# Reordering the paired first-two-chunk matmuls of the output projections on the tensor engine, with the last attention heads' work interleaved by explicit position

A Trainium2 kernel in raw Bass, reviewed for correctness before it was run.

## The reference

~~~python
import math
import jax, jax.numpy as jnp
from jax import lax
import numpy as np
D_MODEL = 2048
BATCH = 1
SEQ = 256
DEPTH = 2
N_MIXERS = 2
RMS_EPS = 1e-6
LN_EPS = 1e-5
CONV_WIDTH = 31
DA_HEADS = 8
DA_HEAD_DIM = D_MODEL // (2 * DA_HEADS)
DA_V_DIM = 2 * DA_HEAD_DIM
ROPE_THETA = 500000.0
ROT_DIM = DA_HEAD_DIM // 4
Q_BLOCK = 128
D_FF = 5504
FFN_CONV_WIDTH = 3
N_CONF = (DEPTH + 1) // 2
N_ATTN = DEPTH // 2
kernel_name = "hybrid_conformer_diffattn_convffn"
def rms_norm(x, g):
    xf = x.astype(jnp.float32)
    y = xf * lax.rsqrt(jnp.mean(xf * xf, axis=-1, keepdims=True) + RMS_EPS)
    return y.astype(x.dtype) * g
def layer_norm(x, g, b):
    xf = x.astype(jnp.float32)
    mu = jnp.mean(xf, axis=-1, keepdims=True)
    var = jnp.mean(jnp.square(xf - mu), axis=-1, keepdims=True)
    y = (xf - mu) * lax.rsqrt(var + LN_EPS)
    return y.astype(x.dtype) * g + b
def causal_dwconv(x, w, b):
    k = w.shape[0]
    c = x.shape[-1]
    y = lax.conv_general_dilated(
        x, w[:, None, :].astype(x.dtype), window_strides=(1,),
        padding=[(k - 1, 0)], dimension_numbers=("NWC", "WIO", "NWC"),
        feature_group_count=c)
    return y + b
def partial_rope(x, positions):
    half = ROT_DIM // 2
    inv_freq = ROPE_THETA ** (-jnp.arange(half, dtype=jnp.float32) / half)
    ang = positions.astype(jnp.float32)[..., None] * inv_freq
    cos = jnp.cos(ang)[:, :, None, :]
    sin = jnp.sin(ang)[:, :, None, :]
    xr = x[..., :ROT_DIM].astype(jnp.float32)
    x1, x2 = xr[..., :half], xr[..., half:]
    rot = jnp.concatenate([x1 * cos - x2 * sin, x2 * cos + x1 * sin], axis=-1)
    return jnp.concatenate([rot.astype(x.dtype), x[..., ROT_DIM:]], axis=-1)
def conformer_conv(x, w_in, b_in, dw, dw_b, ln_g, ln_b, w_out, b_out):
    h = x @ w_in + b_in
    a, gate = jnp.split(h, 2, axis=-1)
    h = a * jax.nn.sigmoid(gate)
    h = causal_dwconv(h, dw, dw_b)
    h = jax.nn.silu(layer_norm(h, ln_g, ln_b))
    return h @ w_out + b_out
def diff_attention(x, positions, w_qkv, lq1, lk1, lq2, lk2, subln_g, w_o, layer_idx):
    b, s, _ = x.shape
    qkv = x @ w_qkv
    q, k, v = jnp.split(qkv, [2 * DA_HEADS * DA_HEAD_DIM, 4 * DA_HEADS * DA_HEAD_DIM], axis=-1)
    q = q.reshape(b, s, 2 * DA_HEADS, DA_HEAD_DIM)
    k = k.reshape(b, s, 2 * DA_HEADS, DA_HEAD_DIM)
    v = v.reshape(b, s, DA_HEADS, DA_V_DIM)
    q = partial_rope(q, positions) * (DA_HEAD_DIM ** -0.5)
    k = partial_rope(k, positions)
    lam_init = 0.8 - 0.6 * math.exp(-0.3 * layer_idx)
    lam = (jnp.exp(jnp.sum(lq1.astype(jnp.float32) * lk1.astype(jnp.float32)))
           - jnp.exp(jnp.sum(lq2.astype(jnp.float32) * lk2.astype(jnp.float32)))
           + lam_init)
    n_blk = s // Q_BLOCK
    q_blocks = q.reshape(b, n_blk, Q_BLOCK, 2 * DA_HEADS, DA_HEAD_DIM).transpose(1, 0, 2, 3, 4)
    key_idx = jnp.arange(s)
    neg = jnp.finfo(jnp.float32).min
    def one_block(args):
        qi, blk = args
        sc = jnp.einsum("bqhd,bkhd->bhqk", qi, k).astype(jnp.float32)
        q_idx = blk * Q_BLOCK + jnp.arange(Q_BLOCK)
        mask = key_idx[None, :] <= q_idx[:, None]
        sc = jnp.where(mask, sc, neg)
        p = jax.nn.softmax(sc, axis=-1).reshape(b, DA_HEADS, 2, Q_BLOCK, s)
        a = p[:, :, 0] - lam * p[:, :, 1]
        return jnp.einsum("bhqk,bkhe->bqhe", a.astype(v.dtype), v)
    o = lax.map(one_block, (q_blocks, jnp.arange(n_blk)))
    o = o.transpose(1, 0, 2, 3, 4).reshape(b, s, DA_HEADS, DA_V_DIM)
    o = rms_norm(o, subln_g) * (1.0 - lam_init)
    return o.reshape(b, s, DA_HEADS * DA_V_DIM) @ w_o
def conv_ffn(x, w_gate, w_up, dw, dw_b, w_down):
    g = causal_dwconv(x @ w_gate, dw, dw_b)
    return (jax.nn.silu(g) * (x @ w_up)) @ w_down
def setup_inputs(seed: int = 0) -> dict:
    key = jax.random.key(seed)
    ks = jax.random.split(key, 32)
    f32 = jnp.float32
    D, F = D_MODEL, D_FF
    def nrm(k, shape, scale):
        return jax.random.normal(k, shape, f32) * scale
    x = jax.random.normal(ks[0], (BATCH, SEQ, D), f32)
    positions = jnp.broadcast_to(jnp.arange(SEQ, dtype=jnp.int32)[None, :], (BATCH, SEQ))
    return {
        "x": x,
        "positions": positions,
        "norm_mix": 1.0 + nrm(ks[1], (DEPTH, D), 0.01),
        "norm_ffn": 1.0 + nrm(ks[2], (DEPTH, D), 0.01),
        "norm_final": 1.0 + nrm(ks[3], (D,), 0.01),
        "conv_w_in": nrm(ks[4], (N_CONF, D, 2 * D), D ** -0.5),
        "conv_b_in": nrm(ks[5], (N_CONF, 2 * D), 0.01),
        "conv_dw": nrm(ks[6], (N_CONF, CONV_WIDTH, D), CONV_WIDTH ** -0.5),
        "conv_dw_b": nrm(ks[7], (N_CONF, D), 0.01),
        "conv_ln_g": 1.0 + nrm(ks[8], (N_CONF, D), 0.01),
        "conv_ln_b": nrm(ks[9], (N_CONF, D), 0.01),
        "conv_w_out": nrm(ks[10], (N_CONF, D, D), D ** -0.5),
        "conv_b_out": nrm(ks[11], (N_CONF, D), 0.01),
        "attn_w_qkv": nrm(ks[12], (N_ATTN, D, 2 * DA_HEADS * DA_HEAD_DIM * 2 + DA_HEADS * DA_V_DIM), D ** -0.5),
        "attn_lq1": nrm(ks[13], (N_ATTN, DA_HEAD_DIM), 0.1),
        "attn_lk1": nrm(ks[14], (N_ATTN, DA_HEAD_DIM), 0.1),
        "attn_lq2": nrm(ks[15], (N_ATTN, DA_HEAD_DIM), 0.1),
        "attn_lk2": nrm(ks[16], (N_ATTN, DA_HEAD_DIM), 0.1),
        "attn_subln_g": 1.0 + nrm(ks[17], (N_ATTN, DA_V_DIM), 0.01),
        "attn_w_o": nrm(ks[18], (N_ATTN, DA_HEADS * DA_V_DIM, D), (DA_HEADS * DA_V_DIM) ** -0.5),
        "ffn_w_gate": nrm(ks[19], (DEPTH, D, F), D ** -0.5),
        "ffn_w_up": nrm(ks[20], (DEPTH, D, F), D ** -0.5),
        "ffn_dw": nrm(ks[21], (DEPTH, FFN_CONV_WIDTH, F), FFN_CONV_WIDTH ** -0.5),
        "ffn_dw_b": nrm(ks[22], (DEPTH, F), 0.01),
        "ffn_w_down": nrm(ks[23], (DEPTH, F, D), F ** -0.5),
    }
def reference(x, positions, norm_mix, norm_ffn, norm_final,
              conv_w_in, conv_b_in, conv_dw, conv_dw_b, conv_ln_g, conv_ln_b,
              conv_w_out, conv_b_out,
              attn_w_qkv, attn_lq1, attn_lk1, attn_lq2, attn_lk2, attn_subln_g, attn_w_o,
              ffn_w_gate, ffn_w_up, ffn_dw, ffn_dw_b, ffn_w_down):
    for i in range(DEPTH):
        h = rms_norm(x, norm_mix[i])
        j = i // N_MIXERS
        if i % N_MIXERS == 0:
            mix = conformer_conv(h, conv_w_in[j], conv_b_in[j], conv_dw[j], conv_dw_b[j],
                                 conv_ln_g[j], conv_ln_b[j], conv_w_out[j], conv_b_out[j])
        else:
            mix = diff_attention(h, positions, attn_w_qkv[j], attn_lq1[j], attn_lk1[j],
                                 attn_lq2[j], attn_lk2[j], attn_subln_g[j], attn_w_o[j], i)
        x = x + mix
        h = rms_norm(x, norm_ffn[i])
        x = x + conv_ffn(h, ffn_w_gate[i], ffn_w_up[i], ffn_dw[i], ffn_dw_b[i], ffn_w_down[i])
    return rms_norm(x, norm_final)
_drawn_inputs = setup_inputs
def setup_inputs(seed=0):
    import zlib
    import numpy as np
    out = dict(_drawn_inputs(seed))
    spreads = {}
    factors = {'norm_mix': 5.653,
     'norm_ffn': 6.009,
     'norm_final': 34.613,
     'conv_b_in': 5.719,
     'conv_ln_g': 5.95,
     'conv_ln_b': 5.543,
     'conv_b_out': 9.286,
     'attn_lq1': 64.0,
     'attn_lk1': 51.52,
     'attn_subln_g': 64.0,
     'ffn_dw_b': 8.0,
     'conv_dw_b': 6.0,
     'attn_lq2': 5.556,
     'attn_lk2': 6.058}
    for name, (base, spread) in spreads.items():
        noise = np.random.default_rng([zlib.crc32(name.encode()), seed]).standard_normal(out[name].shape)
        drawn = base * np.exp(spread * noise) if base else spread * noise
        out[name] = __import__('jax').numpy.asarray(drawn.astype(out[name].dtype))
    for name, factor in factors.items():
        out[name] = (out[name] * factor).astype(out[name].dtype)
    return out
~~~

## The kernel before

This version passed the check below.

Parts that the change does not touch are left out, as marked.

~~~python
from contextlib import ExitStack
import numpy as np
import concourse.bass as bass
from concourse import mybir
P = 128
F32 = mybir.dt.float32
F32R = mybir.dt.float32r
I32 = mybir.dt.int32
ALU = mybir.AluOpType
ACT = mybir.ActivationFunctionType
AX = mybir.AxisListType
HEADS = 8
ROPE_THETA = 500000.0
RMS_EPS = 1e-6
LN_EPS = 1e-5
LAMBDA_INIT = 0.8 - 0.6 * float(np.exp(-0.3))
X_PARTS = 4
STAGES = 4
PIECES = 4
BANKS = 4
BLOCK_TILES = 16
PI_INT = int("3243F6A8885A308D313198A2E03707344A4093822299F31D0082EFA98EC4E6C89", 16)
# ... lines 23 to 33 left out
class Steps:
# ... lines 35 to 46 left out
    def value(self, k):
        return self.base + self.i * self.per + k
    def wait(self, k=None):
        self.engine.wait_ge(self.sem, self.value(self.k if k is None else k))
def trunk(nc, x_in, positions, norm_mix, norm_ffn, norm_final, conv_w_in, conv_b_in, conv_dw, conv_dw_b,
          conv_ln_g, conv_ln_b, conv_w_out, conv_b_out, attn_w_qkv, attn_lq1, attn_lk1, attn_lq2, attn_lk2,
          attn_subln_g, attn_w_o, ffn_w_gate, ffn_w_up, ffn_dw, ffn_dw_b, ffn_w_down, rope_rows, out):
    _, T, D = x_in.shape
    F = ffn_w_gate.shape[2]
    TAPS = conv_dw.shape[1]
    FTAPS = ffn_dw.shape[1]
    KD, KF, TB = D // P, F // P, T // P
    PAD, FPAD = TAPS - 1, FTAPS - 1
    SCALE = float(P) ** -0.5
    ROT = 32
    assert T == 256 and TB == 2 and KD == 16 and D == HEADS * 2 * P and F % P == 0 and KF % 2 == 1
    DOWN = [min(BLOCK_TILES, KF - k) for k in range(0, KF, BLOCK_TILES)]
    ND = len(DOWN)
    assert ND == 3
    B, C = {}, {}
# ... lines 67 to 72 left out
    PE_TAPS = TAPS // 2
    AHEAD = TAPS - 4
    CONSTS = 6
# ... lines 76 to 79 left out
    GATE = {"up0": 0, "up1": KF}
    ACTED = {"up0": KD, "up1": KD + KF}
    BATCH = 4
# ... lines 83 to 87 left out
    SQ = {name: n * KD for n, name in enumerate(["input", "conv_out", "down0", "wo", "down1"])}
    SQA = {name: 2 + n * (KD + 1) for n, name in enumerate(SQ)}
    STAT = {name: n for n, name in enumerate(SQ)}
    with ExitStack() as ctx:
        def sb(name, shape, dt=F32, stack=ctx):
            return stack.enter_context(nc.sbuf_tensor("sb_" + name, shape, dt))
        def sem(name):
            return ctx.enter_context(nc.semaphore(name))
# ... lines 96 to 177 left out
        acc = ctx.enter_context(nc.psum_tensor("acc", [P, BANKS, 2 * T], F32))
        aux = ctx.enter_context(nc.psum_tensor("aux", [P, 4, 2 * T], F32))
# ... lines 180 to 213 left out
        def _(sp):
            def load(i, n, view, k0, tiles, chunk, before="split"):
                per, first = n
                if before == "split":
                    sp.wait_ge(lo_ready, 2 * per * i + 2 * (first - STAGES) + 2 - SPLIT0)
                elif before == "used":
                    sp.wait_ge(pieces_done, 2 * per * i + 2 * (first - STAGES) + 2)
                slot = first % STAGES
                sp.dma_start(stage[:, slot, 0:tiles * P].rearrange("p (k n) -> p k n", n=P),
# ... lines 223 to 289 left out
        def _(pool):
# ... lines 291 to 302 left out
            MAGIC = 1.5 * 2.0 ** 23
            PIECE_COUNT, SCALES = 5, (18, 9, 0)
# ... lines 305 to 323 left out
            own.wait()
            nc.gpsimd.tensor_scalar(quot[:, :], ang[:, :], -1.0, None, ALU.mult).then_inc(angle_ready, 1)
            own.done()
        @block.scalar
        def _(act):
# ... lines 329 to 337 left out
            def hi(i, n, h, tiles=BLOCK_TILES, free=True):
# ... lines 339 to 342 left out
                if free:
                    act.wait_ge(pieces_done, 2 * per * i + 2 * first + h + 1 - PIECES)
                nc.scalar.activation(w_hi[:, (2 * first + h) % PIECES, 0:size],
                                     stage[:, first % STAGES, off:off + size], ACT.Copy).then_inc(hi_ready, 1)
            def copy_corr(i, base_block, block_n, chunk_n, corr_n):
                act.wait_ge(pieces_done, 2 * 4 * i + 2 * (base_block + block_n) + 2)
                nc.scalar.activation(corr[:, chunk_n % BANKS, :], acc[:, chunk_n % BANKS, T:2 * T],
                                     ACT.Copy).then_inc(corr_ready, 1)
            def operand(i, dst, src, scale, oper):
                nc.scalar.activation(dst, src, ACT.Copy, scale=scale).then_inc(operand_hi, 1)
            def rms_root(n):
# ... lines 354 to 358 left out
            with act.Fori(0, KD // BANKS) as i:
                for j in range(BANKS):
                    c = BANKS * i + j
                    act.wait_ge(x_kept, BANKS * i + j + 1)
                    nc.scalar.activation(x_op[:, c, :], resid[:, c, :], ACT.Copy,
                                         scale=par_d[:, bass.ds(c, 1)]).then_inc(x_scaled, 1)
# ... lines 365 to 374 left out
            def conv_in_turn(i, first):
                for e in range(2):
                    if not first:
                        dev_square(2 * i + e - 2, e)
                    elif e == 0:
                        rms_root(STAT["input"])
                    act.wait_ge(evacuated, 4 * i + 2 * e + 1 + BANKS)
                    nc.scalar.activation(acted[:, e, :], scaled[:, 0, :], ACT.Sigmoid,
                                         bias=par_d[:, bass.ds(6 * KD + 2 * i + e, 1)]).then_inc(gate_acted, 1)
# ... lines 384 to 402 left out
            for b in range(KD // BATCH):
                act.wait_ge(ln_scaled, b + 1)
                for c in range(BATCH * b, BATCH * (b + 1)):
                    nc.scalar.activation(conv[:, c, :], conv[:, c, :], ACT.Silu,
                                         bias=par_c[:, 2 * KD + c:2 * KD + c + 1],
                                         scale=par_c[:, KD + c:KD + c + 1]).then_inc(ln_silu, 1)
                act.wait_ge(ln_silu, BATCH * (b + 1))
                nc.scalar.activation(conv_op[:, BATCH * b:BATCH * (b + 1), 0:T], conv[:, BATCH * b:BATCH * (b + 1), :],
                                     ACT.Copy).then_inc(operand_hi, 1)
            def residual_chunk(i, chunk, m, gain, sq, last, j):
                act.wait_ge(evacuated, 4 * i + chunk + 1 + BANKS)
                act.wait_ge(sq_added, sq + 4 * i + j - 1)
                scale = par_d[:, bass.ds(gain * KD + m, 1)]
# ... lines 416 to 452 left out
            def hidden_high(i, name, e):
                act.wait_ge(value_ready, GATE[name] + 2 * i + e + 1)
                operand(i, hidden[:, 2 * i + e, 0:T], acted[:, e, :], 1.0, 0)
            def up_turn(i, name, layer, first=None, pairs=2):
                for e in range(pairs):
                    n = B[name] + 2 * e
# ... lines 459 to 571 left out
        def _(dve):
            own = Steps(dve, dve_step)
            def lo(i, n, h, tiles=BLOCK_TILES):
                per, first = n
                size, off = pieces_of(tiles)[h] * P, h * pieces_of(tiles)[0] * P
                dve.wait_ge(hi_ready, 2 * per * i + 2 * first + h + 1 - SPLIT0)
                slot = (2 * first + h) % PIECES
                nc.vector.tensor_tensor(w_lo[:, slot, 0:size], stage[:, first % STAGES, off:off + size],
                                        w_hi[:, slot, 0:size].bitcast(F32), ALU.subtract).then_inc(lo_ready, 1)
            def chunk_sum(dst, i, chunk_n, corr_n):
                dve.wait_ge(corr_ready, 4 * i + corr_n + 1)
                nc.vector.tensor_tensor(dst, acc[:, chunk_n % BANKS, 0:T], corr[:, chunk_n % BANKS, :],
                                        ALU.add).then_inc(evacuated, 1)
                dve.wait_ge(evacuated, 4 * i + chunk_n + 1 + BANKS)
            def low_part(dst, src, scale, count):
                dve.wait_ge(operand_hi, count)
# ... lines 588 to 590 left out
            def add_square(i, per, count, slot, sq):
                dve.wait_ge(squared, per * i + count)
                dve.wait_ge(sq_added, sq)
                nc.vector.tensor_tensor(sq_sum[:, :], sq_sum[:, :], square[:, slot, :],
                                        ALU.add).then_inc(sq_added, 1)
            def rms(n):
                dve.wait_ge(root_ready, n + 1)
# ... lines 598 to 600 left out
            for e in range(2):
                nc.vector.memset(gate_in[:, e, 0:FPAD], 0.0).then_inc(evacuated, 1)
                nc.vector.memset(glu[:, e, 0:PAD], 0.0).then_inc(dev_added, 1)
            nc.vector.memset(const[:, 0:1], RMS_EPS).then_inc(evacuated, 1)
            nc.vector.memset(const[:, 1:2], LN_EPS).then_inc(evacuated, 1)
            nc.vector.memset(const[:, 2:3], float(np.pi / 2)).then_inc(sq_added, 1)
            nc.vector.memset(sq_sum[:, :], 0.0).then_inc(sq_added, 1)
# ... lines 608 to 611 left out
            with dve.Fori(0, KD // BANKS) as i:
                for j in range(BANKS):
                    dve.wait_ge(x_turned, BANKS * i + j + 1)
                    nc.vector.tensor_copy(resid[:, BANKS * i + j, :], aux[:, j, 0:T]).then_inc(x_kept, 1)
            with dve.Fori(0, KD // 2) as i:
                for j in range(2):
# ... lines 618 to 621 left out
            own.wait()
            nc.vector.tensor_reduce(lam_sum[:, :], lam_prod[:, :, :], AX.X, ALU.add).then_inc(lam_summed, 1)
            dve.wait_ge(lam_exped, 1)
            own.mark(nc.vector.tensor_tensor(lam_neg[:, :], lam_exp[:, 1:2], lam_exp[:, 0:1], ALU.subtract))
# ... lines 626 to 628 left out
            def scale_chunk(i, e):
                for g in range(2):
                    dve.wait_ge(pieces_done, 2 * 4 * i + 2 * (2 * e + g) + 2)
                    nc.vector.tensor_tensor(scaled[:, g, :], acc[:, 2 * e + g, 0:T], rms_t[:, :],
                                            ALU.mult).then_inc(evacuated, 1)
            def gated(i, e):
                c = 2 * i + e
                dve.wait_ge(gate_acted, 2 * i + e + 1)
                dve.wait_ge(evacuated, 4 * i + 2 * e + 2 + BANKS)
                return nc.vector.scalar_tensor_tensor(
                    out=glu[:, e, PAD:PAD + T], in0=scaled[:, 1, :], scalar=par_d[:, bass.ds(5 * KD + c, 1)],
# ... lines 640 to 688 left out
            for c in range(2):
                nc.vector.tensor_tensor(conv[:, c, :], conv[:, c, :], neg_shift[:, :], ALU.add).then_inc(deviated, 1)
            own.done()
            dve.wait_ge(angle_ready, 1)
# ... lines 693 to 706 left out
            dve.wait_ge(last_taps, 1)
            nc.vector.tensor_tensor(conv[:, KD - 1, :], aux[:, 1, 0:T], part[:, 0, :], ALU.add).then_inc(deviated, 1)
            own.done()
            def batch(b):
# ... lines 711 to 732 left out
            def norm_low(b):
                dve.wait_ge(operand_hi, OPER["norm"] + b + 1)
                nc.vector.tensor_tensor(conv_op[:, batch(b), T:2 * T], conv[:, batch(b), :],
                                        conv_op[:, batch(b), 0:T].bitcast(F32), ALU.subtract).then_inc(operand_ready, 1)
            less_mean(0)
            dve.wait_ge(ln_root, 1)
# ... lines 739 to 757 left out
            def residual_chunk(i, blocks_per_turn, block_n, chunk_n, m, bias):
                bank = chunk_n % BANKS
                dve.wait_ge(pieces_done, 2 * blocks_per_turn * i + 2 * block_n + 2)
                own.mark(nc.vector.scalar_tensor_tensor(out=summed[:, 0, :], in0=acc[:, bank, T:2 * T], scalar=bias,
                                                        in1=resid[:, m, :], op0=ALU.add, op1=ALU.add))
                own.wait()
                nc.vector.tensor_tensor(resid[:, m, :], acc[:, bank, 0:T], summed[:, 0, :],
                                        ALU.add).then_inc(evacuated, 1)
                dve.wait_ge(evacuated, 4 * i + chunk_n + 1 + BANKS)
            def next_operand(i, name, j, m, gain, last):
                if not last:
# ... lines 769 to 803 left out
            def hidden_low(i, name, e):
                low_part(hidden[:, 2 * i + e, :], acted[:, e, :], 1.0, OPER[name] + 2 * i + e + 1)
            def up_turn(i, name, layer, first=None, pairs=2):
                for e in range(pairs):
                    n = B[name] + 2 * e
# ... lines 809 to 811 left out
                    nc.vector.tensor_tensor(summed[:, 0, :], acc[:, (C[name] + 2 * e) % BANKS, 0:T],
                                            corr[:, (C[name] + 2 * e) % BANKS, :], ALU.add).then_inc(evacuated, 1)
                    if first is not None and e == 0:
                        rms(STAT[first])
# ... lines 816 to 818 left out
                    elif first is None:
                        hidden_low(i - 1, name, 1)
                    dve.wait_ge(evacuated, 4 * i + C[name] + 2 * e + 1 + BANKS)
                    own.mark(nc.vector.tensor_tensor(gate_in[:, e, FPAD:FPAD + T], summed[:, 0, :], rms_t[:, :],
                                                     ALU.mult))
# ... lines 824 to 840 left out
                    nc.vector.tensor_tensor(summed[:, 1, :], acc[:, (C[name] + 2 * e + 1) % BANKS, 0:T],
                                            corr[:, (C[name] + 2 * e + 1) % BANKS, :],
                                            ALU.add).then_inc(evacuated, 1)
                    lo(i, (4, n + 3), 1)
                    dve.wait_ge(evacuated, 4 * i + C[name] + 2 * e + 2 + BANKS)
                    own.mark(nc.vector.tensor_tensor(summed[:, 1, :], summed[:, 1, :], rms_t[:, :], ALU.mult))
                    dve.wait_ge(gate_acted, ACTED[name] + 2 * i + e + 1)
# ... lines 848 to 850 left out
            def up(name, layer, before):
# ... lines 852 to 862 left out
                hidden_low(KF // 2, name, 0)
            out_projection("conv_out", 2, lambda m: par_c[:, bass.ds(3 * KD + m, 1)])
            up("up0", 0, "conv_out")
            down("down0", 1, False)
            def tables():
# ... lines 868 to 874 left out
            def maxima(i):
                dve.wait_ge(scored, i)
                for e in range(2):
                    own.mark(nc.vector.tensor_tensor(score[:, e, :], aux[:, e, 0:3 * P],
                                                     mask[:, :, :].rearrange("p b k -> p (b k)"), ALU.add))
                masked = own.k
                for e in range(2):
# ... lines 882 to 884 left out
                own.wait()
                nc.vector.tensor_scalar(biases[:, :], maxes[:, :], -SCALE, None, ALU.mult).then_inc(biased, 1)
            def combine(i):
                dve.wait_ge(exped, 4 * i)
                own.mark(nc.vector.reciprocal(recips[:, :], sums[:, :]))
                own.wait()
                own.mark(nc.vector.tensor_scalar(lam_rec[:, :], recips[:, 2:4], lam_neg[:, 0:1], None, ALU.mult))
                own.wait()
                for b, (lo_, up_) in enumerate(((0, P), (P, 3 * P))):
                    own.mark(nc.vector.tensor_scalar(negl[:, lo_:up_], expo[:, 1, lo_:up_], lam_rec[:, b:b + 1], None,
                                                     ALU.mult))
                scaled_2 = own.k
                for b, (lo_, up_) in enumerate(((0, P), (P, 3 * P))):
                    own.wait(scaled_2 - 1 + b)
                    ins = nc.vector.scalar_tensor_tensor(out=probs[:, lo_:up_], in0=expo[:, 0, lo_:up_],
                                                         scalar=recips[:, b:b + 1], in1=negl[:, lo_:up_],
                                                         op0=ALU.mult, op1=ALU.add)
                ins.then_inc(prob_ready, 1)
            def qk_turn(i, before):
                for j in range(4):
# ... lines 905 to 907 left out
                    if j == 0 and before:
                        maxima(i)
                    elif j == 0:
                        rms(STAT["down0"])
                        tables()
# ... lines 913 to 918 left out
                    nc.vector.tensor_tensor(qk_t[0:ROT, j, :], qk_t[0:ROT, j, :], rot[:, 1, :],
                                            ALU.add).then_inc(qk_ready, 1)
                    if j == 1 and before:
                        combine(i)
            MAXIMA, COMBINE = 2 + 4, 2 + 2
# ... lines 924 to 930 left out
            def o_sums(i, e):
                dve.wait_ge(o_squared, 2 * i + e + 1)
                nc.vector.tensor_tensor(o_sum[:, e, :], o_sq[:, e, 0:T], o_sq[:, e, T:2 * T],
                                        ALU.add).then_inc(o_summed, 1)
            def o_scale(i, e):
                dve.wait_ge(o_root, 2 * i + e + 1)
# ... lines 937 to 942 left out
            def heads_lo(i, e):
                dve.wait_ge(o_normed, 2 * i + e + 1)
                for v in range(2):
                    low_part(heads_op[:, 4 * i + 2 * e + v, :], o_n[:, e, v * T:(v + 1) * T], subln[:, v:v + 1],
                             OPER["attn"] + 4 * i + 2 * e + v + 1)
            def v_turn(i, first):
                for j in range(4):
# ... lines 950 to 954 left out
                    if first and j == 0:
                        maxima(HEADS)
                    elif first and j == 1:
                        combine(HEADS)
                    elif j == 0:
                        o_sums(i - 1, 0)
                    elif j == 1:
                        o_scale(i - 1, 0)
                        o_sums(i - 1, 1)
                    elif j == 2 and not first:
                        o_scale(i - 1, 1)
                    elif j == 3 and not first:
                        heads_lo(i - 1, 0)
                        heads_lo(i - 1, 1)
# ... lines 969 to 983 left out
            own.done()
            out_projection("wo", 3, lambda m: 0.0)
            up("up1", 1, "wo")
            down("down1", 4, True)
            dve.wait_ge(row_root, 1)
# ... lines 989 to 991 left out
            for h in range(2):
                rows = out_rows[:, 0, h * D // 2:(h + 1) * D // 2]
                nc.vector.tensor_scalar(rows, rows, row_rms[:, 0:1], None, ALU.mult).then_inc(row_scaled[0], 1)
        @block.tensor
        def _(pe):
            def block_mm(i, blocks_per_turn, block_n, chunk_n, operand, k0, tiles, first, last, arrivals=(),
                         halfway=None):
                bank = chunk_n % BANKS
                if first:
                    pe.wait_ge(evacuated, 4 * i + chunk_n + 1)
                k = 0
                for h, size in enumerate(pieces_of(tiles)):
                    pe.wait_ge(lo_ready, 2 * blocks_per_turn * i + 2 * block_n + h + 1 - SPLIT0)
                    slot = (2 * block_n + h) % PIECES
                    if h == 1 and halfway:
                        halfway()
                    for q in range(size):
                        for tile, count in arrivals:
                            if tile == k:
                                pe.wait_ge(operand_ready, count)
                        ins = products(bank, slot, q, operand, k0 + k, first and k == 0, last and k == tiles - 1)
                        k += 1
                    ins.then_inc(pieces_done, 1)
            def products(bank, slot, q, operand, k, begin, end):
                nc.tensor.matmul(acc[:, bank, :], w_hi[:, slot, q * P:(q + 1) * P], operand[:, k, :],
                                 start=begin, stop=end, skip_group_check=True)
                return nc.tensor.matmul(acc[:, bank, T:2 * T], w_lo[:, slot, q * P:(q + 1) * P],
                                        operand[:, k, 0:T], start=False, stop=end, skip_group_check=True)
            def stat(n, sq):
                pe.wait_ge(sq_added, sq)
                nc.tensor.matmul(aux[:, 3, T:2 * T], ones[:, :], sq_sum[:, :], start=True,
                                 stop=True).then_inc(stat_ready, 1)
            def turn_rows(bank, at, src, rows):
                return nc.tensor.transpose(aux[:, bank, at:at + rows], src, ident[0:rows, 0:rows])
            pe.wait_ge(consts_ready, CONSTS)
            pe.wait_ge(par_d_loaded, 16 * 4)
            nc.tensor.transpose(acc[:, 0, 0:7 * KD], rows_d[:, :], ident[0:7 * KD, 0:7 * KD]).then_inc(par_turned, 1)
            for c in range(KD):
                if c % (KD // X_PARTS) == 0:
                    pe.wait_ge(x_loaded[c // (KD // X_PARTS)], 16)
                if c >= BANKS:
                    pe.wait_ge(x_kept, c + 1 - BANKS)
                for b in range(TB):
                    ins = nc.tensor.transpose(aux[:, c % BANKS, b * P:(b + 1) * P],
                                              x_rows[:, b, c * P:(c + 1) * P], ident[:, :])
                ins.then_inc(x_turned, 1)
            def block_f32(i, n, arriving):
                pe.wait_ge(evacuated, 4 * i + n + 1)
                pe.wait_ge(landed[n % STAGES], 16 * (i + 1))
                for k in range(KD):
# ... lines 1042 to 1045 left out
                    if k in (KD // 2 - 1, KD - 1):
                        ins.then_inc(pieces_done, 1)
            def dev_stats(c, j, begin, end):
                pe.wait_ge(deviated, c + 1)
                nc.tensor.matmul(aux[:, 3, 0:T], ones[:, :], conv[:, c, :], start=begin, stop=end,
                                 skip_group_check=True)
                pe.wait_ge(dev_squared, c + 1)
                nc.tensor.matmul(aux[:, 2, 0:T], ones[:, :], dev_sq[:, j, :], start=begin, stop=end,
                                 skip_group_check=True).then_inc(dev_added, 1)
            def conv_in_turn(i):
                for n in range(4):
                    block_f32(i, n, False)
                    if n % 2 == 1:
                        dev_stats(2 * i - 2 + n // 2, n // 2, False, False)
            block_f32(0, 0, True)
            block_f32(0, 1, False)
            stat(STAT["input"], SQA["input"] + KD)
            pe.wait_ge(par_c_loaded, 16 * 6)
            turn_rows(1, 0, rows_c[:, :], 4 * KD + 2).then_inc(par_turned, 1)
            for c in range(KD):
                ins = turn_rows(2, c * TAPS, rows_t[:, c * P:(c + 1) * P], TAPS)
            ins.then_inc(par_turned, 1)
            for n in range(2, 4):
                block_f32(0, n, False)
            pe.wait_ge(par_f_loaded, 16 * 4)
            for k in range(FTAPS + 1):
                ins = turn_rows(0, k * 2 * KF, rows_f[:, k, :], 2 * KF)
            ins.then_inc(par_turned, 1)
            for n in range(4):
                block_f32(1, n, False)
                if n == 1:
                    pe.wait_ge(first_conv, 1)
                    nc.tensor.matmul(aux[:, 1, 0:T], ones[:, :], conv[:, 0, :], start=True,
                                     stop=True).then_inc(shift_ready, 1)
                elif n >= 2:
                    dev_stats(n - 2, n - 2, n == 2, False)
            with pe.Fori(2, KD // 2) as i:
                conv_in_turn(i)
            pe.wait_ge(diag_ready, 1)
            pe.wait_ge(last_gated, 1)
            for k in range(PE_TAPS):
                tap = TAPS - PE_TAPS + k
                ins = nc.tensor.matmul(aux[:, 1, 0:T], diagonals[:, k * P:(k + 1) * P], glu[:, 1, tap:tap + T],
                                       start=k == 0, stop=k == PE_TAPS - 1)
            ins.then_inc(last_taps, 1)
            for e in range(2):
                dev_stats(KD - 2 + e, e, False, e == 1)
            def pair_mm(name, operand, arrivals, between=None):
                for n in range(2):
                    pe.wait_ge(evacuated, C[name] + n + 1)
                for k in range(KD):
                    h, q = divmod(k, KD // 2)
                    if q == 0:
                        for n in range(2):
                            pe.wait_ge(lo_ready, 2 * (B[name] + n) + h + 1 - SPLIT0)
                    if between:
                        between(k)
                    if k in arrivals:
                        pe.wait_ge(operand_ready, arrivals[k])
                    for n in range(2):
                        ins = products((C[name] + n) % BANKS, (2 * (B[name] + n) + h) % PIECES, q, operand, k,
                                       k == 0, k == KD - 1)
                        if q == KD // 2 - 1 and n == 0:
                            ins.then_inc(pieces_done, 1)
                        elif k == KD - 1:
                            ins.then_inc(pieces_done, 2)
            pair_mm("conv_out", conv_op, {k: OPER["norm"] + k // BATCH + 1 for k in range(0, KD, BATCH)})
            for j in range(2, 4):
                block_mm(0, 4, B["conv_out"] + j, C["conv_out"] + j, conv_op, 0, KD, True, True)
            def plain(name, operand):
                with pe.Fori(1, KD // 4) as i:
                    for j in range(4):
                        block_mm(i, 4, B[name] + j, C[name] + j, operand, 0, KD, True, True)
            def up(name, before):
                arrivals = ((0, OPER[name] - 1), (KD - 1, OPER[name]))
                block_mm(0, 4, B[name], C[name], normed, 0, KD, True, True, arrivals)
                stat(STAT[before], SQA[before] + KD)
                for j in range(1, 4):
                    block_mm(0, 4, B[name] + j, C[name] + j, normed, 0, KD, True, True)
                with pe.Fori(1, KF // 2) as i:
                    for j in range(4):
                        block_mm(i, 4, B[name] + j, C[name] + j, normed, 0, KD, True, True)
                for j in range(2):
                    block_mm(KF // 2, 4, B[name] + j, C[name] + j, normed, 0, KD, True, True)
            def turn_out(i, j):
                pe.wait_ge(fin_ready, 4 * i + j + 1)
                for b in range(TB):
                    ins = nc.tensor.transpose(aux[:, j % 2, b * P:(b + 1) * P], fin[:, j % 2, b * P:(b + 1) * P],
                                              ident[:, :])
                ins.then_inc(fin_turned, 1)
            def down_turn(i, name, arrivals, last=False, first_turn=False):
                for j in range(4):
                    for q in range(ND):
                        block_mm(i, 4 * ND, B[name] + ND * j + q, C[name] + j, hidden, BLOCK_TILES * q, DOWN[q],
                                 q == 0, q == ND - 1, arrivals[q] if j == 0 else ())
                        if last and q == 0 and not (first_turn and j == 0):
                            turn_out(i - (j == 0), (j - 1) % 4)
            def down(name, hidden_name, last=False):
                base = OPER[hidden_name]
                arrivals = [((0, base + 16),), ((0, base + 32),), ((0, base + KF - 1), (DOWN[2] - 1, base + KF))]
                if last:
                    down_turn(0, name, arrivals, last, True)
                with pe.Fori(1 if last else 0, KD // 4) as i:
                    down_turn(i, name, arrivals, last)
            plain("conv_out", conv_op)
            up("up0", "conv_out")
            down("down0", "up0")
            def scores(i):
                pe.wait_ge(qk_ready, 4 * i)
                for e in range(2):
                    nc.tensor.matmul(aux[:, e, 0:P], qk_t[:, e, 0:P], qk_t[:, 2 + e, 0:P], start=True, stop=True)
                    ins = nc.tensor.matmul(aux[:, e, P:3 * P], qk_t[:, e, P:2 * P], qk_t[:, 2 + e, :], start=True,
# ... lines 1158 to 1164 left out
            def qk_turn(i, before):
                for j in range(4):
                    block_mm(i, 4, B["qk"] + j, C["qk"] + j, normed, 0, KD, True, True,
                             () if before or j else ((0, OPER["attn"] - 1), (KD - 1, OPER["attn"])),
                             {1: lambda: scores(i), 3: lambda: turn_probs(i)}.get(j) if before else None)
                    if j == 0 and not before:
                        stat(STAT["down0"], SQA["down0"] + KD)
            qk_turn(0, False)
            with pe.Fori(1, HEADS) as i:
                qk_turn(i, True)
            def turn_v(i, e):
                pe.wait_ge(v_ready, 4 * i + 2 * e + 2)
                if e == 1:
                    pe.wait_ge(v_kept, 2 * i + 1)
                for b in range(TB):
                    for v in range(2):
                        ins = nc.tensor.transpose(aux[:, 0, (2 * b + v) * P:(2 * b + v + 1) * P],
                                                  v_feat[:, 2 * e + v, b * P:(b + 1) * P], ident[:, :])
                ins.then_inc(v_turned, 1)
            def outputs(i, e):
                pe.wait_ge(v_kept, 2 * i + e + 1)
                head = 2 * i + e
                for v in range(2):
                    nc.tensor.matmul(aux[:, 1 + e, v * T:(v + 1) * T], v_tok[:, e, 0, v * P:(v + 1) * P],
                                     probs_t[:, head, 0:T], start=True, stop=False, skip_group_check=True)
                    ins = nc.tensor.matmul(aux[:, 1 + e, v * T + P:(v + 1) * T], v_tok[:, e, 1, v * P:(v + 1) * P],
                                           probs_t[:, head, T:T + P], start=False, stop=True, skip_group_check=True)
                ins.then_inc(o_ready, 1)
            def o_stats(i, e):
                pe.wait_ge(o_summed, 2 * i + e + 1)
                nc.tensor.matmul(aux[:, 3, e * T:(e + 1) * T], ones[:, :], o_sum[:, e, :], start=True,
                                 stop=True).then_inc(o_stat, 1)
            def v_turn(i, first):
                for j in range(4):
                    block_mm(i, 4, B["v"] + j, C["v"] + j, normed, 0, KD, True, True,
                             halfway=(lambda: scores(HEADS)) if first and j == 1 else None)
                    if j == 0 and not first:
                        turn_v(i - 1, 1)
                        outputs(i - 1, 0)
                    elif j == 1 and not first:
                        o_stats(i - 1, 0)
                        outputs(i - 1, 1)
                    elif j == 2:
                        if first:
                            turn_probs(HEADS)
                        else:
                            o_stats(i - 1, 1)
                        turn_v(i, 0)
            v_turn(0, True)
            pe.wait_ge(prob_kept, HEADS)
            with pe.Fori(1, KD // 4) as i:
                v_turn(i, False)
            last = KD // 4 - 1
            def last_heads(k):
                if k == 0:
                    outputs(last, 0)
                elif k == 3:
                    turn_v(last, 1)
                elif k == 5:
                    o_stats(last, 0)
                elif k == 6:
                    outputs(last, 1)
                elif k == 9:
                    o_stats(last, 1)
            pair_mm("wo", heads_op, {0: OPER["wo"] - 4, KD - 4: OPER["wo"] - 2, KD - 2: OPER["wo"]}, last_heads)
            for j in range(2, 4):
                block_mm(0, 4, B["wo"] + j, C["wo"] + j, heads_op, 0, KD, True, True)
            plain("wo", heads_op)
            up("up1", "wo")
            down("down1", "up1", True)
            turn_out(KD // 4 - 1, 3)
            pe.wait_ge(sq_added, SQA["down1"] + KD)
            for b in range(TB):
                ins = nc.tensor.matmul(aux[:, 3, T + b:T + b + 1], sq_sum[:, b * P:(b + 1) * P], ones[:, 0:1],
                                       start=True, stop=True)
            ins.then_inc(stat_ready, 1)
_OUT = (1, 256, 2048)
_NAMES = ["x", "positions", "norm_mix", "norm_ffn", "norm_final", "conv_w_in", "conv_b_in", "conv_dw", "conv_dw_b",
          "conv_ln_g", "conv_ln_b", "conv_w_out", "conv_b_out", "attn_w_qkv", "attn_lq1", "attn_lk1", "attn_lq2",
          "attn_lk2", "attn_subln_g", "attn_w_o", "ffn_w_gate", "ffn_w_up", "ffn_dw", "ffn_dw_b", "ffn_w_down"]
def kernel(**inputs):
    import concourse.bacc as bacc
    from concourse.bass_utils import run_bass_kernel_spmd
    nc = bacc.Bacc("TRN2", target_bir_lowering=False, num_devices=1, dynamic_dma_scratch_size=1024)
    arrays = {f"in_{name}": np.ascontiguousarray(inputs[name]) for name in _NAMES}
    half = 16
    frequency = np.float32(ROPE_THETA) ** (-np.arange(half, dtype=np.float32) / np.float32(half))
    arrays["in_rope_rows"] = np.stack([np.tile(frequency, 2), np.repeat([-1.0, 1.0], half)], 1).astype(np.float32)
    args = [nc.dram_tensor(k, a.shape, mybir.dt.from_np(a.dtype), kind="ExternalInput").ap()
            for k, a in arrays.items()]
    out = nc.dram_tensor("out_dram", _OUT, F32, kind="ExternalOutput").ap()
    trunk(nc, *args, out)
    result = run_bass_kernel_spmd(nc, [arrays], core_ids=[0])
    return result.results[0]["out_dram"]
~~~

## The change

The helper `pair_mm`, which computes the first two output chunks of a projection together, now takes an explicit list of (chunk, k) positions and a table of extra steps keyed by position. For `conv_out` the list keeps the alternating order. For `wo` the first chunk runs its first eight k-tiles alone, the second chunk then runs its eight, and the remaining eight alternate, so the tensor engine can start once the first weight piece is split and need not hold for the second block's. The waits for a bank and for a weight piece move to the first product that needs them, and the last heads' transposes, outputs and statistics are placed between products to fill the gaps.

~~~diff
--- before.py
+++ after.py
@@ -1089,28 +1089,32 @@
                                        start=k == 0, stop=k == PE_TAPS - 1)
             ins.then_inc(last_taps, 1)
             for e in range(2):
                 dev_stats(KD - 2 + e, e, False, e == 1)
-            def pair_mm(name, operand, arrivals, between=None):
-                for n in range(2):
-                    pe.wait_ge(evacuated, C[name] + n + 1)
-                for k in range(KD):
+            def pair_mm(name, operand, arrivals, order, steps):
+                begun = set()
+                for n, k in order:
                     h, q = divmod(k, KD // 2)
-                    if q == 0:
-                        for n in range(2):
-                            pe.wait_ge(lo_ready, 2 * (B[name] + n) + h + 1 - SPLIT0)
-                    if between:
-                        between(k)
-                    if k in arrivals:
+                    if k == 0:
+                        pe.wait_ge(evacuated, C[name] + n + 1)
+                    if (n, h) not in begun:
+                        pe.wait_ge(lo_ready, 2 * (B[name] + n) + h + 1 - SPLIT0)
+                        begun.add((n, h))
+                    if (n, k) in steps:
+                        steps[n, k]()
+                    if n == 0 and k in arrivals:
                         pe.wait_ge(operand_ready, arrivals[k])
-                    for n in range(2):
-                        ins = products((C[name] + n) % BANKS, (2 * (B[name] + n) + h) % PIECES, q, operand, k,
-                                       k == 0, k == KD - 1)
-                        if q == KD // 2 - 1 and n == 0:
-                            ins.then_inc(pieces_done, 1)
-                        elif k == KD - 1:
-                            ins.then_inc(pieces_done, 2)
-            pair_mm("conv_out", conv_op, {k: OPER["norm"] + k // BATCH + 1 for k in range(0, KD, BATCH)})
+                    ins = products((C[name] + n) % BANKS, (2 * (B[name] + n) + h) % PIECES, q, operand, k,
+                                   k == 0, k == KD - 1)
+                    if q == KD // 2 - 1 and n == 0:
+                        ins.then_inc(pieces_done, 1)
+                    elif k == KD - 1:
+                        ins.then_inc(pieces_done, 2)
+            def together(start):
+                return ([(n, k) for n in range(2) for k in range(start)]
+                        + [(n, k) for k in range(start, KD) for n in range(2)])
+            pair_mm("conv_out", conv_op, {k: OPER["norm"] + k // BATCH + 1 for k in range(0, KD, BATCH)},
+                    together(0), {})
             for j in range(2, 4):
                 block_mm(0, 4, B["conv_out"] + j, C["conv_out"] + j, conv_op, 0, KD, True, True)
             def plain(name, operand):
                 with pe.Fori(1, KD // 4) as i:
@@ -1214,20 +1218,13 @@
             pe.wait_ge(prob_kept, HEADS)
             with pe.Fori(1, KD // 4) as i:
                 v_turn(i, False)
             last = KD // 4 - 1
-            def last_heads(k):
-                if k == 0:
-                    outputs(last, 0)
-                elif k == 3:
-                    turn_v(last, 1)
-                elif k == 5:
-                    o_stats(last, 0)
-                elif k == 6:
-                    outputs(last, 1)
-                elif k == 9:
-                    o_stats(last, 1)
-            pair_mm("wo", heads_op, {0: OPER["wo"] - 4, KD - 4: OPER["wo"] - 2, KD - 2: OPER["wo"]}, last_heads)
+            pair_mm("wo", heads_op, {0: OPER["wo"] - 4, KD - 4: OPER["wo"] - 2, KD - 2: OPER["wo"]},
+                    together(KD // 2),
+                    {(0, 0): lambda: outputs(last, 0), (0, 5): lambda: turn_v(last, 1),
+                     (1, 1): lambda: o_stats(last, 0), (1, 2): lambda: outputs(last, 1),
+                     (0, 9): lambda: o_stats(last, 1)})
             for j in range(2, 4):
                 block_mm(0, 4, B["wo"] + j, C["wo"] + j, heads_op, 0, KD, True, True)
             plain("wo", heads_op)
             up("up1", "wo")
~~~

## The check

The check is the build for the chip, then a run in the instruction-level simulator with its race detector on. The run must end, and the outputs must be finite and agree with the reference within bounds. The ways it can end:

A. it passes
B. a data race: two accesses to the same memory (SBUF, PSUM or DRAM) that nothing orders, a PSUM bank conflict among them
C. a semaphore race: a wait that different increments can meet, or an increment or clear that is not ordered with a wait and can change what the wait sees
D. deadlock or hang: instructions wait on each other for ever, whether the build finds the cycle, the simulator stops, or the run times out
E. NaN or inf turns up in an output or on the way
F. wrong values: finite, but they differ from the reference by more than the check allows
G. a read of memory that was never written or still holds another tile's data, or an access out of bounds
H. the build refuses the kernel: no space, an operand or instruction that the hardware rules do not allow, or a check of the builder such as low-precision accumulation
I. the chip stops the program with an error

## The review, before the run

Only the tensor engine's program changes, so the question is which waits moved later, which increments moved earlier, and whether anything leaned on the old places. KD is 16, so a piece is 8 k-tiles. Write p0, p1 for block 0's pieces and p2, p3 for block 1's.

**Order and indices.** `together(0)` gives (0,0),(1,0),(0,1)…, the old `conv_out` order. `together(8)` gives (0,0..7), (1,0..7), then alternating pairs for k = 8..15. Every (n,k) appears once and k ascends within each n, so the `k == 0` start and `k == KD - 1` stop are right for each bank. All five step keys, (0,0), (0,5), (1,1), (1,2) and (0,9), occur once and in the old sequence. The lambdas are called at once, with `last` = 3.

**`pieces_done`.** (0,7) adds 1, (0,15) adds 1 and (1,15) adds 2, for a total of 4 as before. The first increment now comes after 8 products, ahead of `o_stats(last, 0)` and `outputs(last, 1)`. The visible waiter on that count is `hi` for piece 4, which overwrites slot 0 at `2 * first + h + 1 - PIECES`. Slot 0 holds p0, read only by (0,0..7), so it is free. p2's slot needs a count of 3, which only (1,15) supplies. Evacuation of chunk 0 needs a count of 2, from (0,15), after every step.

**`evacuated` and `lo_ready`.** Bank C+1 is waited for at (1,0), before its first write. Each (n,h) waits once through `begun`. p2 is waited for at (1,0), p1 at (0,8) and p3 at (1,8). Each wait precedes the first read of its slot.

**`operand_ready`.** Arrivals are tested only for n = 0. (0,k) precedes (1,k) everywhere, so the second chunk is covered. For `wo`, OPER-4 is waited at (0,0), OPER-2 at (0,12) and OPER at (0,14).

**Least trusted place: `outputs(last, 0)` at (0,0).** It used to run after waits for bank C+1 and p2, and now runs without them. It writes `aux` bank 1, last read by the vector engine in `o_scale(last - 1, 0)`. In the final `v_turn`, the vector engine runs `o_scale(i - 1, 0)` and then `o_sums(i - 1, 1)`. At j == 2 the tensor engine runs `o_stats(i - 1, 1)`, which waits on `o_summed`. So the tensor engine has already synchronised past that read. ScalarE's squares of the bank precede it through `o_squared`. `v_tok` is covered by `v_kept >= 7`.

**Other steps.**
- `turn_v(last, 1)` writes bank 0 and waits for `v_ready >= 16` and `v_kept >= 7` itself.
- `o_stats(last, 0)` writes bank 3 after `o_summed >= 7`. On the vector engine that follows `o_scale(last - 1, 1)`, which waits on the root read from bank 3.
- `outputs(last, 1)` writes bank 2 after that same wait and `v_kept >= 8`.
- `o_stats(last, 1)` still follows the p3 wait, since (1,8) precedes (0,9).

**Deadlock.** At every wait in the new order, the tensor engine has already issued at least the increments it had issued there before. The p2 wait was formerly met before `outputs(last, 0)`, so the other engines can supply it without that step. Moving it later and (0,7)'s increment earlier cannot close a cycle.

**PSUM bits and numerics.** The Trainium skill's PSUM page says a `first_mm` matmul clears bits for its whole bank. Each bank of `acc` carries one open group, and the steps write only `aux`. Accumulation order within each bank is unchanged, so values should match the earlier version. No shape, dtype or allocation changes.

The remaining doubt is an unseen consumer in the omitted scalar or vector tails that took the first `pieces_done` increment as proof that `outputs(last, 1)` had finished. The visible consumers use their own semaphores (`o_summed`, `o_root`, `o_normed`).

Chances: A 93%, B 3%, C 1%, D 1.5%, E 0.2%, F 0.6%, G 0.3%, H 0.3%, I 0.1%.

Forecast: A.

## The result

The version passed the check.

## Why

The change touches only the tensor engine's program. It delays some waits and moves one `pieces_done` increment earlier, so the main questions are whether every delayed wait still precedes the first access it guards and whether an early increment frees something still in use.

**Bank and weight waits.** With KD = 16, `together(KD // 2)` gives (0,0..7), (1,0..7), then alternating pairs from k = 8. The wait `pe.wait_ge(evacuated, C[name] + n + 1)` now sits at each chunk's own k = 0. That is its starting matmul, the first write to its `acc` bank. `begun` makes each weight piece wait once, at the first product that reads it: (0,0), (1,0), (0,8) and (1,8).

**`pieces_done`.** The increments are 1 at (0,7), 1 at (0,15) and 2 at (1,15). The condition `elif k == KD - 1` gives (1,7) nothing, and this matters. Had the second chunk's first piece been counted when it finished, the count past the base would have reached 2 before (0,8). The vector engine's `residual_chunk` waits for at least 2 on chunk 0, so it could have read an `acc` bank still being accumulated. `hi` for the sixth piece also waits for 2, and it could have overwritten the slot that (0,8..15) read. That variant was not run.

**`operand_ready`.** The test is `n == 0 and k in arrivals`. It covers the second chunk because (0,k) precedes (1,k) in both lists. An order with (1,k) first at one of the arrival positions could have read operand tiles before their wait (not run).

**`outputs(last, 0)` at (0,0).** This step lost the earlier waits for the second chunk's bank and weights. It writes `aux` bank 1. One wait that remains is `o_stats(i - 1, 1)` in the last `v_turn`, with i = 3, which waits for `o_summed` to reach 2·2 + 1 + 1 = 6. The vector engine issues that sixth `o_sums` after `o_scale(i - 1, 0)`. The tensor engine is therefore past the bank's previous use, for head 4, if `o_scale` is its last reader. The step also waits for `v_kept` to reach 7.

**Later steps.** `turn_v(last, 1)` at (0,5) now also comes before the second chunk's two waits; it carries its own, `v_ready` at 16 and `v_kept` at 7. `o_stats(last, 0)` needs `o_summed` at 7, and `outputs(last, 1)` follows it and needs `v_kept` at 8. The five steps keep their former order, and all five keys occur once in the list, so none is dropped. A key missing from the list would have silently left its step out.

**Deadlock.** Up to each wait the tensor engine has issued at least the increments it had issued there before. The second block's weight wait used to come before `outputs(last, 0)` and was met then, so it does not depend on that step.

**Not settled.** The bodies that read `aux` banks 1 to 3 for the heads are among the lines left out, so the account of bank 1 is an inference that the passing race detector supports. The pass does not show whether the new order is faster; no timing is printed.

## On a chip

No chip run is shown. The PSUM page of the Trainium skill says two engines on one bank and quadrant at once raise an error and can corrupt data, so the earlier write to `aux` bank 1 must be ordered after the bank's last read on the chip as well; the `o_summed` chain is one such order. The visible order of `o_scale` before `o_sums` on the vector engine rests on that engine's in-order queue.

## The review in hindsight

The forecast of A was right. The deciding step was to pick out `outputs(last, 0)` as a step that "now runs without" two earlier waits, and then to look for another order: `o_stats(i - 1, 1)` in the final `v_turn`, which waits on an `o_summed` that the vector engine raises after `o_scale(i - 1, 0)`. `turn_v(last, 1)` at (0,5) lost the same two waits; the review listed its own waits without saying so. The review also counted `pieces_done` increment by increment and matched values to the slot or bank they free, though it did not name the slot of p1, which a count of 2 frees.

One small looseness: "Slot 0 holds p0" reads as an absolute slot, while the code uses `(2 * (B[name] + n) + h) % PIECES` and the value of `B["wo"]` is not printed. The argument survives, because four consecutive pieces always take four different slots out of four.

The statements that `o_scale` reads bank 1 and that the root is read from bank 3 concern lines left out. The review kept a doubt about unseen consumers, which was fair.

## What to carry to other kernels

When a wait moves from the top of a loop to its first use, list every other access that used to follow it, including unrelated work interleaved there, and find for each a remaining wait that orders it. When products are reordered under a shared counter, write out the value after each increment and check which slot or bank that value releases. Where a wait is made in only one branch, such as `n == 0`, check that this branch comes first at every position of every order passed in.
